# A change to a kernel

A Trainium2 kernel in raw Bass. Each change is traced through the code before it is run; then its result is given, and at the end why.

## The inputs

From the reference program:

~~~python
D_MODEL = 1024
BATCH = 1
SEQ = 2048
DEPTH = 1
DEC_BATCH = 1
DEC_SEQ = 32
PAST_LEN = 1024
CHUNK = 64
D_MIX = D_MODEL
ML_HEADS = 4
ML_DIM = 128
ML_WIDTH = ML_HEADS * ML_DIM
SB_HEADS = 8
SB_DIM = 64
SB_WIDTH = SB_HEADS * SB_DIM
Q_BLOCK = 128
D_FF = 2816
CONV_W = 3
EPS = 1e-6
SPLIT_SIZES = (ML_WIDTH, ML_WIDTH, ML_WIDTH, ML_WIDTH, ML_HEADS, ML_HEADS, SB_WIDTH, SB_WIDTH, SB_WIDTH)
D_IN = 4 * ML_WIDTH + 2 * ML_HEADS + 3 * SB_WIDTH
kernel_name = "hymba_mlstm_stickbreaking_convffn_step"
_drawn_inputs = setup_inputs
def setup_inputs(seed: int = 0) -> dict:
    key = jax.random.key(seed)
    ks = jax.random.split(key, 32)
    nrm = lambda k, shape: jax.random.normal(k, shape, jnp.float32)
    return {
        "x_prompt": nrm(ks[0], (BATCH, SEQ, D_MODEL)),
        "x_sample": nrm(ks[1], (DEC_BATCH, DEC_SEQ, D_MODEL)),
        "c_prompt": nrm(ks[2], (BATCH, D_MODEL)),
        "c_sample": nrm(ks[3], (DEC_BATCH, D_MODEL)),
        "state_mlstm_c": 0.1 * nrm(ks[4], (DEPTH, DEC_BATCH, ML_HEADS, ML_DIM, ML_DIM)),
        "state_mlstm_n": 0.5 * nrm(ks[5], (DEPTH, DEC_BATCH, ML_HEADS, ML_DIM)),
        "state_mlstm_m": 0.5 * nrm(ks[6], (DEPTH, DEC_BATCH, ML_HEADS)),
        "cache_sb_k": nrm(ks[7], (DEPTH, DEC_BATCH, PAST_LEN, SB_HEADS, SB_DIM)),
        "cache_sb_v": nrm(ks[8], (DEPTH, DEC_BATCH, PAST_LEN, SB_HEADS, SB_DIM)),
        "state_ffn_conv": nrm(ks[9], (DEPTH, DEC_BATCH, CONV_W - 1, 2 * D_FF)),
        "w_ada": 0.5 * D_MODEL ** -0.5 * nrm(ks[10], (DEPTH, D_MODEL, 6 * D_MODEL)),
        "b_ada": 0.01 * nrm(ks[11], (DEPTH, 6 * D_MODEL)),
        "norm1_w": 1.0 + 0.02 * nrm(ks[12], (DEPTH, D_MODEL)),
        "w_in": D_MODEL ** -0.5 * nrm(ks[13], (DEPTH, D_MODEL, D_IN)),
        "b_ig": 0.1 * nrm(ks[14], (DEPTH, ML_HEADS)),
        "b_fg": 3.0 + 0.5 * nrm(ks[15], (DEPTH, ML_HEADS)),
        "ml_norm_w": 1.0 + 0.02 * nrm(ks[16], (DEPTH, ML_HEADS, ML_DIM)),
        "sb_q_norm_w": 1.0 + 0.02 * nrm(ks[17], (DEPTH, SB_DIM)),
        "sb_k_norm_w": 1.0 + 0.02 * nrm(ks[18], (DEPTH, SB_DIM)),
        "sb_out_norm_w": 1.0 + 0.02 * nrm(ks[19], (DEPTH, SB_WIDTH)),
        "w_out": D_MIX ** -0.5 * nrm(ks[20], (DEPTH, D_MIX, D_MODEL)),
        "norm2_w": 1.0 + 0.02 * nrm(ks[21], (DEPTH, D_MODEL)),
        "w_up": D_MODEL ** -0.5 * nrm(ks[22], (DEPTH, D_MODEL, 2 * D_FF)),
        "w_conv": CONV_W ** -0.5 * nrm(ks[23], (DEPTH, CONV_W, 2 * D_FF)),
        "b_conv": 0.01 * nrm(ks[24], (DEPTH, 2 * D_FF)),
        "w_down": D_FF ** -0.5 * nrm(ks[25], (DEPTH, D_FF, D_MODEL)),
    }
def setup_inputs(seed=0):
    import zlib
    import numpy as np
    out = dict(_drawn_inputs(seed))
    spreads = {}
    factors = {'cache_sb_k': 4.362,
     'b_fg': 2.693,
     'ml_norm_w': 8.0,
     'sb_q_norm_w': 8.0,
     'sb_k_norm_w': 2.823,
     'sb_out_norm_w': 8.0,
     'norm2_w': 2.784,
     'b_conv': 8.0}
    for name, (base, spread) in spreads.items():
        noise = np.random.default_rng([zlib.crc32(name.encode()), seed]).standard_normal(out[name].shape)
        drawn = base * np.exp(spread * noise) if base else spread * noise
        out[name] = __import__('jax').numpy.asarray(drawn.astype(out[name].dtype))
    for name, factor in factors.items():
        out[name] = (out[name] * factor).astype(out[name].dtype)
    return out
~~~

## The kernel

This version passes the check below. Parts that the changes do not touch are left out, as marked.

~~~python
from contextlib import ExitStack
import numpy as np
import concourse.bass as bass
from concourse import mybir
F32 = mybir.dt.float32
F32R = mybir.dt.float32r
ACT = mybir.ActivationFunctionType
ALU = mybir.AluOpType
AX = mybir.AxisListType
P = 128
D = 1024
KD = D // P
SEQ, DEC, PAST = 2048, 32, 1024
NPT = SEQ // P
NT = NPT + 1
TOK = NT * P
MH, MD = 4, 128
SH, SD = 8, 64
# ... lines 19 to 32 left out
def at_least(eng, sem, value):
    if not (isinstance(value, int) and value <= 0):
        eng.wait_ge(sem, value)
def tok(t):
    return bass.ds(t * P, P)
class Kernel:
    def __init__(self, nc, ctx, dram):
        self.nc, self.ctx, self.d = nc, ctx, dram
        self.nsem, self.own = 0, []
    def sem(self, name):
        self.nsem += 1
        self.own.append(self.nc.alloc_semaphore(f"{name}_{self.nsem}"))
# ... lines 45 to 47 left out
        self.own = []
# ... lines 49 to 63 left out
class Turn:
    def __init__(self, t, j, q):
        self.t, self.j, self.q, self.u = t, j, q, j % 2
    def ahead(self, n):
        return Turn(self.t + n, (self.j + n) % 4, self.q + (self.j + n) // 4)
# ... lines 69 to 78 left out
def front(k, c, gc, dec):
# ... lines 80 to 85 left out
    NR, NW, NS, NB, NX = 2, 12, 3, 4, 3
    AHEAD = NW - KD
    BY_ACT = 4
# ... lines 89 to 119 left out
    with ExitStack() as s:
# ... lines 121 to 146 left out
        acc = psum(nc, s, "pacc", [P, NB, W5])
        R = psum(nc, s, "pR", [P, 4, W5])
        block = s.enter_context(nc.Block())
        ada = h_plain[1][:, :, 0:4 * W5]
        bias, rows = h_plain[0][0:2, 0, 0:4 * W5], h_plain[0][0:2, 1, 0:4 * W5]
        x = lambda t: xs[:, t % NX]
        junk = xs[:, NX]
        xT = lambda t: R[:, 2 * (t % 2):2 * (t % 2) + 2].rearrange("p b n -> p (b n)")
        which = lambda t: slice(int(t == NPT), int(t == NPT) + 1)
# ... lines 156 to 163 left out
        end_a, end_b, end_m, before = (row[0:1, 0:HN].rearrange("o (h n) -> o h n", n=NT) for row in (FG, AB, LF, W1))
# ... lines 165 to 229 left out
        def _(act):
            copy = lambda to, at: nc.scalar.activation(to, at, ACT.Copy)
            def spread(t):
# ... lines 233 to 236 left out
                nc.scalar.activation(st[:, t % NX, 1:2], st[:, t % NX, 0:1], ACT.Sqrt, bias=c["eps"][:],
                                     scale=1.0 / D).then_inc(std1_ready, 1)
# ... lines 239 to 249 left out
            def shift(t):
                act.wait_ge(x_turned, t + 1)
                act.wait_ge(scale1, 1)
                for kk in range(BY_ACT):
                    op = nc.scalar.activation(h_raw(t)[:, kk], xT(t)[:, kk * P:(kk + 1) * P], ACT.Identity,
                                              bias=c["mod"][:, kk, which(t)], scale=c["A1"][:, kk, which(t)])
                op.then_inc(act_part, 1)
                act.wait_ge(act_part, t + 1)
                act.wait_ge(dve_part, t + 1)
                copy(hH[:, :, tok(t)], h_raw(t)).then_inc(h_high, 1)
# ... lines 260 to 275 left out
            def std(m):
                act.wait_ge(reduced, m + 1)
                nc.scalar.activation(nst[:, m % 2, 1], nst[:, m % 2, 0], ACT.Sqrt, bias=c["eps"][:],
                                     scale=1.0 / SD).then_inc(std_ready, 1)
# ... lines 280 to 346 left out
        def _(dve):
# ... lines 348 to 353 left out
            def shift(t):
                dve.wait_ge(x_turned, t + 1)
                for kk in range(BY_ACT, KD):
                    op = v.tensor_scalar(h_raw(t)[:, kk], xT(t)[:, kk * P:(kk + 1) * P], c["A1"][:, kk, which(t)],
                                         c["mod"][:, kk, which(t)], ALU.mult, ALU.add)
                op.then_inc(dve_part, 1)
# ... lines 360 to 499 left out
        def _(pool):
            g_ = nc.gpsimd
            def split_low(q):
                pool.wait_ge(w_high, q + 1)
                g_.tensor_tensor(weight(q, 1), raw[:, q % NR], weight(q, 0).bitcast(F32), ALU.subtract).then_inc(w_low, 1)
            def low(t):
                pool.wait_ge(h_high, t + 1)
                to = hL[:, :, tok(t)] if t < NPT else hH[:, :, SEQ + DEC:SEQ + 2 * DEC]
                own = tok(t) if t < NPT else slice(SEQ, SEQ + DEC)
                g_.tensor_tensor(to, h_plain[1][:, :, own], hH[:, :, own].bitcast(F32), ALU.subtract).then_inc(h_low, 1)
            def store_gates():
# ... lines 511 to 514 left out
                pool.dma_start(d["gates_d"][:, SEQ + DEC:], pad[:]).then_inc(pad_stored, 16)
# ... lines 516 to 556 left out
            sel(out=pad[:], in_=pad[:], compare_op=ALU.is_ge, fill=FAR, base=-MH,
                pattern=[[0, P - DEC]], channel_multiplier=1).then_inc(rows_set, 1)
# ... lines 559 to 687 left out
def attention(k, c):
# ... lines 689 to 703 left out
    M = len(scored)
# ... lines 705 to 717 left out
    for u in range(len(names)):
        own = [m for m in range(M) if duo_of[m] == u]
# ... lines 720 to 724 left out
    before = lambda h: sum(items[n][0] == SAMPLE or items[n][1] < h for n in scored if items[n][0] != SAMPLE or h > 3)
# ... lines 726 to 736 left out
    with ExitStack() as s:
# ... lines 738 to 741 left out
        S = sbuf(nc, s, "aS", [P, RS, W5])
# ... lines 743 to 760 left out
        def blocks(n):
# ... lines 762 to 798 left out
        def _(sp):
# ... lines 800 to 821 left out
            def load_sample():
                own = tok(NPT)
                sp.dma_start(xq[:], d["proj_out"][5, own, :]).then_inc(past_k_in, 16)
                for x, g, cache, sem in ((xk, 6, "past_k", past_k_in), (vs, 3, "past_v", past_v_in)):
                    sp.dma_start(x[:, 0:NPB], d[cache].rearrange("(b p) n -> p b n", p=P)).then_inc(sem, 16)
                    sp.dma_start(x[:, NPB], d["proj_out"][g, own, :]).then_inc(sem, 16)
                sp.wait_ge(sample_set, 3)
                sp.dma_start(d["o_d"][SEQ + DEC:, :], blank[0:P - DEC]).then_inc(sample_stored, 16)
            def store(n):
# ... lines 831 to 836 left out
                else:
                    for j in range(4):
                        at = (4 * h + j) * SD
                        sp.dma_start(d["o_d"][SEQ:SEQ + DEC, at:at + SD],
                                     ofs[j * DEC:(j + 1) * DEC, h, j * SD:(j + 1) * SD]).then_inc(sample_stored, 16)
# ... lines 842 to 873 left out
        def _(act):
            def passing(n, m):
                act.wait_ge(z_ready, m + 1)
                at_least(act, left_ready, m - RB + 1)
                nc.scalar.activation(part(B, RB, n), part(Z, NZ, n), ACT.Sigmoid, scale=-1.0).then_inc(pass_ready, 1)
# ... lines 879 to 907 left out
        def _(dve):
            v = nc.vector
            def passed(n, m):
# ... lines 911 to 915 left out
                v.tensor_tensor_scan(buf[:, a:b][:, ::-1], part(B, RB, n)[:, ::-1], nought[:, 0:width(n)],
                                     buf[:, b:b + 1], ALU.mult, ALU.add).then_inc(left_ready, 1)
# ... lines 918 to 933 left out
            v.tensor_tensor(halves[:], c["ident"][:, 0:SD], c["ident"][:, SD:P], ALU.add).then_inc(nought_set, 1)
# ... lines 935 to 1038 left out
def mlstm_output_ffn(k, c, gc, dec):
# ... lines 1040 to 1056 left out
    parts_joined, down_joined = k.sems("sample_parts_joined", "down_parts_joined")
# ... lines 1058 to 1060 left out
    x1_stored = [k.sem("x1_stored0"), k.sem("x1_stored1")]
    h2_stored = [k.sem("h2_stored0"), k.sem("h2_stored1")]
    (squared, root_ready, inverse_ready, x1_scaled, x1_turned, h2_act, h2_dve) = k.sems(
        "x1_squared", "x1_root", "x1_inverse", "x1_scaled", "x1_turned", "h2_act_part", "h2_dve_part")
    BY_ACT = 4
    (gate_in, rows_in, summed, std_ready, rstd_ready, normed, weighted, y_ready, y_turned,
     y_high, y_low, mix_ready, gated, x1_ready) = k.sems(
# ... lines 1068 to 1070 left out
    WT = (SEQ + DEC) // NV
    KH = KD // 2
    WIDE, NARROW = 3 * WT, 2 * WT
# ... lines 1074 to 1082 left out
    blocks_in, b21_in = k.sems("h2_blocks_loaded", "b21_loaded")
# ... lines 1084 to 1093 left out
    t_ready, t_high, t_low, b_low = k.sems("h2_sums", "h2_sums_high", "h2_sums_low", "b_low")
# ... lines 1095 to 1110 left out
    HEAD, SLOTS, SUMS, U_AT, STD, LEFT, TAIL = 2272, 28896, 122080, 142560, 156416, 183040, 207616
    with ExitStack() as s:
# ... lines 1113 to 1115 left out
        with ExitStack() as over:
            xT = psum(nc, over, "exT", [P, D])
            yT = psum(nc, over, "eyT", [P, D])
            acc = psum(nc, over, "eacc", [P, 2, D])
# ... lines 1120 to 1127 left out
        blocks = placed(nc, "fblocks", HEAD, [P, KD, NARROW])
# ... lines 1129 to 1161 left out
        with ExitStack() as over:
# ... lines 1163 to 1165 left out
            mix = sbuf(nc, over, "emix", [P, 2, D])
            res = sbuf(nc, over, "ex", [P, 2, D])
            xn = sbuf(nc, over, "exn", [P, 2, D])
            h2 = sbuf(nc, over, "eh2", [P, 2, KD, P])
# ... lines 1170 to 1206 left out
        sample = lambda i: int(isinstance(i.t, int) and i.t == NPT)
        first = lambda i: isinstance(i.t, int) and i.t == 0
        final = Turn(NPT, NPT % 4, NPT // 4)
        def modulated(i, kk):
            return c["A2"][:, kk, sample(i):sample(i) + 1], c["mod"][:, 3 * KD + kk, sample(i):sample(i) + 1]
        def h2_free(eng, i):
            at_least(eng, h2_stored[i.u], 16 * (2 * i.q + i.j // 2))
        stdH, stdL = std[:, 0], std[:, 1]
        bank_sf, bank_sg, bank_a, bank_b, bank_c, bank_e = (up_acc[:, n, 0:WT] for n in range(6))
        T4, B11, T1, T2, B21, T3, B22 = range(7)
        hi = lambda n: right[:, n, 0]
        lo = lambda n: right[:, n, 1]
        plain = lambda n: right_plain[:, n, 1]
        f1, f2, g1, g2 = (raw[:, j, a * KH:(a + 1) * KH] for j in range(2) for a in range(2))
        fixed = lambda g: isinstance(g, int)
        F, G = range(2)
# ... lines 1223 to 1239 left out
        def _(sp):
# ... lines 1241 to 1248 left out
            def tile_slot(i):
# ... lines 1250 to 1259 left out
                if isinstance(i.t, int) and i.t == NPT - 1:
# ... lines 1261 to 1263 left out
                    sp.dma_start(blocks[:], d["h2_d"][:, :, WT:WIDE]).then_inc(blocks_in, 16)
# ... lines 1265 to 1276 left out
            def load_second(g, i):
                sp.wait_ge(w_low[G], g + 1)
                sp.dma_start(raw[:, G, KH:KD], d["w_up"].rearrange("(q p) n -> p q n", p=P)
                             [:, KH:KD, bass.ds(FF + i * P, P)]).then_inc(raw_in[G], 16)
            def store_sums(i):
                own = bass.ds(i, 1)
# ... lines 1283 to 1286 left out
            def load_sum(n, g, i):
                sp.wait_ge(done[("P5", "P6", "P7", "P3")[n]], g)
                own = bass.ds(i, 1)
                sp.dma_start(sums[:, n].bitcast(F32).rearrange("p a k e -> p (a k e)"),
                             d["sums_d"][own, n].rearrange("o p e -> p (o e)")).then_inc(sums_in[n // 2], 16)
            def store_wide(i):
                sp.wait_ge(act_ready, i + 1)
                own = bass.ds(i, 1)
# ... lines 1295 to 1299 left out
            def store_narrow(i):
                sp.wait_ge(act_ready, NF + i + 1)
                own = bass.ds(i, 1)
                full, rest = divmod(WIDE, P)
                at = P - rest
                sp.dma_start(d["act_d"][full, :, own, rest:].rearrange("p o e -> p (o e)"), V[:, 0, 0:at]).then_inc(act_stored, 16)
# ... lines 1306 to 1379 left out
            sp.wait_ge(t_ready, 4)
            sp.wait_ge(b_low, 3)
            stored_rows(TOK)
            sp.dma_start(late_blocks[:], d["h2_d"][:, :, WIDE + WT:SEQ + DEC]).then_inc(blocks_in, 16)
# ... lines 1384 to 1388 left out
            sp.dma_start(plain(B11), d["h2_d"][:, 0:KH, WIDE:WIDE + WT]).then_inc(h_in, 16)
# ... lines 1390 to 1394 left out
            sp.dma_start(plain(B21), d["h2_d"][:, KH:KD, WIDE:WIDE + WT]).then_inc(b21_in, 16)
# ... lines 1396 to 1416 left out
            sp.wait_ge(t_ready, 8)
            sp.wait_ge(b_low, 6)
# ... lines 1419 to 1431 left out
            for u in range(2):
                sp.wait_ge(x1_stored[u], 16 * len(range(u, NT, 2)))
# ... lines 1434 to 1457 left out
        def _(pool):
            def first_low_half(j):
                pool.wait_ge(w_high[j], 1)
                nc.gpsimd.tensor_tensor(upL[:, j], raw[:, j], upH[:, j].bitcast(F32), ALU.subtract).then_inc(w_low[j], 1)
# ... lines 1462 to 1469 left out
            def body(t, u, r, first):
                pool.wait_ge(h_ready, t + 1)
                pool.dma_start(d["h_d"][tok(t), :], H[:, u].rearrange("p h e -> p (h e)")).then_inc(stored[u], 16)
                if not (isinstance(t, int) and t == NPT):
                    pool.wait_ge(wo_high, t + 1)
                    at = bass.ds(t, 1)
                    nc.gpsimd.tensor_tensor(halves(wL)[:, at], wL_plain[:, at], halves(wH)[:, at].bitcast(F32),
                                            ALU.subtract).then_inc(wo_low, 1)
            tiles(pool, body)
            def store(i):
                pool.wait_ge(x1_ready, i.t + 1)
                pool.dma_start(d["x1_d"][tok(i.t), :], mix[:, i.u]).then_inc(x1_stored[i.u], 16)
# ... lines 1482 to 1486 left out
            def store_h2(i):
                pool.wait_ge(h2_act, i.t + 1)
                pool.wait_ge(h2_dve, i.t + 1)
                pool.dma_start(d["h2_d"][:, :, tok(i.t)], h2[:, i.u]).then_inc(h2_stored[i.u], 16)
            turns_of_four(pool, store)
            store_h2(final)
            for n in range(SWITCH - 1):
                store_y(n)
            for kk in range(0, NF, 2):
                pool.wait_ge(second_high, kk + 1)
                top, low = row(kk)
                nc.gpsimd.tensor_tensor(low, ring[:, kk % NR], top.bitcast(F32), ALU.subtract).then_inc(second_low[0], 1)
# ... lines 1499 to 1503 left out
        def _(act):
            def spread(i):
# ... lines 1506 to 1512 left out
                nc.scalar.activation(st[:, i.j, 2, 0:MH], st[:, i.j, 0, 0:MH], ACT.Sqrt, bias=c["eps"][:], scale=1.0 / MD)
                nc.scalar.activation(st[:, i.j, 2, MH:MH + 1], st[:, i.j, 0, MH:MH + 1], ACT.Sqrt, bias=c["eps"][:],
                                     scale=1.0 / W5).then_inc(std_ready, 1)
            def high(i):
                act.wait_ge(y_turned, i.t + 1)
                at_least(act, mix_ready, i.t - 1)
                nc.scalar.activation(yH[:, i.u], yT[:].rearrange("p (j e) -> p j e", e=P), ACT.Copy).then_inc(y_high, 1)
            def squares(i):
                act.wait_ge(x1_ready, i.t + 1)
                at_least(act, x1_scaled, i.t - 1)
                nc.scalar.activation(sq[:], mix[:, i.u], ACT.Square, accum_out=xst[:, i.u, 0:1]).then_inc(squared, 1)
                act.wait_ge(squared, i.t + 1)
                nc.scalar.activation(xst[:, i.u, 1:2], xst[:, i.u, 0:1], ACT.Sqrt, bias=c["eps"][:],
                                     scale=1.0 / D).then_inc(root_ready, 1)
            def scale_rows(i):
                act.wait_ge(inverse_ready, i.t + 1)
                at_least(act, x1_turned, i.t - 1)
                nc.scalar.activation(xn[:, i.u], mix[:, i.u], ACT.Copy, scale=xst[:, i.u, 2:3]).then_inc(x1_scaled, 1)
            def shift(i):
                act.wait_ge(x1_turned, i.t + 1)
                h2_free(act, i)
                for kk in range(BY_ACT):
# ... lines 1535 to 1548 stand in the diff
                    high_half(G, 0)
                if isinstance(i.t, int) and i.t == NPT - 3:
                    act.wait_ge(h_in, 16)
                    nc.scalar.activation(stdH, std_plain[:], ACT.Copy).then_inc(h_high, 1)
            copy = lambda to, at: nc.scalar.activation(to, at, ACT.Copy)
            def high_half(j, g, narrow=False):
                cols = slice(KH if narrow and j == G else 0, KD)
                act.wait_ge(raw_in[j], 16 * g + 16)
                if j == F:
                    at_least(act, done["P2"], g)
                    if not narrow:
                        at_least(act, done["SF"], g)
                else:
                    at_least(act, done["P4"], g)
                    if not narrow:
                        at_least(act, done["SG"], g)
                copy(upH[:, j, cols], raw[:, j, cols]).then_inc(w_high[j], 1)
            def high_sum(n, g):
                if n == 0:
                    at_least(act, sums_stored, 64 * g)
                act.wait_ge(sums_ready, 4 * g + n + 1)
                if n < 2:
                    at_least(act, done[("P5", "P6")[n]], g)
                copy(sums[:, n, 0], tmp[:, n] if n < 2 else sums_plain[:, n, 1]).then_inc(s_high, 1)
            def high_block(n, own):
                copy(hi(n), own).then_inc(b_high, 1)
            def high_t(n, count):
                act.wait_ge(t_ready, count)
                copy(hi(n), plain(n)).then_inc(t_high, 1)
            def seed_b(g, wide):
                act.wait_ge(done["P1"], g + 1)
                at_least(act, g_taken, 2 * g - 1 if wide else NF + g)
                copy(bank_b, bank_a).then_inc(seeded_b, 1)
            def take_e(g):
                act.wait_ge(done["P5"], g + 1)
                at_least(act, c12_taken, g)
                copy(E[:], bank_e).then_inc(e_taken, 1)
            def seed_c(g):
                act.wait_ge(done["P6"], g + 1)
                at_least(act, c12_taken, g)
                copy(bank_c, bank_b).then_inc(seeded_c, 1)
            def take_c11(g, at):
                act.wait_ge(done["P2"], g + 1)
                if not (fixed(g) and g == 0):
                    act.wait_ge(conv_done, 2 * g - 1)
                copy(U[:, F, at:at + WT], bank_a).then_inc(f_taken, 1)
            def take_c21(g, at):
# ... lines 1596 to 1598 left out
                copy(U[:, G, at:at + WT], bank_b).then_inc(g_taken, 1)
            def take_sf(g):
# ... lines 1601 to 1603 left out
                copy(U[:, F, 2:2 + WT], bank_sf).then_inc(f_taken, 1)
            def take_sg(g):
# ... lines 1606 to 1608 left out
                copy(U[:, G, 2:2 + WT], bank_sg).then_inc(g_taken, 1)
# ... lines 1610 to 1612 left out
            def wide_slot(g):
# ... lines 1614 to 1623 left out
                high_sum(3, g + 1)
                take_c21(g, 2 + WT)
                take_sg(g)
                high_half(G, g + 1)
            def narrow_slot(g, width):
# ... lines 1629 to 1631 left out
                seed_c(g)
                take_c11(g, 2)
                high_half(F, g + 1, True)
                take_c21(g, 2)
                high_half(G, g + 1, True)
            def first_high(kk):
                act.wait_ge(*first_row_in(kk))
                copy(row(kk)[0], row_plain(kk)).then_inc(row_high, 1)
            def act_high(n):
                at, w, t = act_of(n)
                act.wait_ge(act_in[n % 3], 16 * (n // 3) + 16)
                copy(at[:, 0, :, 0:w], acts_plain[n % 3][:, 1, :, 0:w]).then_inc(a_high, 1)
            act.preload_act_table_set("natural_log_exp_and_others")
            act.wait_ge(ones_ready, 4)
            def body(t, u, r, first):
                act.wait_ge(qkv_in[u], 48 * r + 48)
                if not first:
                    act.wait_ge(turned, t - 1)
                    act.wait_ge(u_ready, t - 1)
                nc.scalar.activation(ks[:, u], x[:, u, 1], ACT.Copy, scale=MD ** -0.5).then_inc(k_scaled, 1)
# ... lines 1652 to 1658 left out
                if not (isinstance(t, int) and t == NPT):
                    act.wait_ge(wo_in[u], 16 * r + 16)
                    at = bass.ds(t, 1)
                    nc.scalar.activation(halves(wH)[:, at], wL_plain[:, at], ACT.Copy).then_inc(wo_high, 1)
            tiles(act, body)
            for t in range(3):
                spread(Turn(t, t, 0))
# ... lines 1666 to 1700 stand in the diff
            seed_b(g, True)
            silu(g - 1, WIDE)
            take_e(g)
            seed_c(g)
            act.wait_ge(h_in, 32)
            high_block(B11, plain(B11))
            take_c11(g, 2 + WT)
            high_t(T1, 5)
            high_t(T2, 6)
            take_sf(g)
            high_half(F, NF, True)
            act.wait_ge(b21_in, 16)
            high_block(B21, plain(B21))
            act.wait_ge(done["P3"], NF)
            high_block(B22, late_blocks[:, KH:KD])
            take_c21(g, 2 + WT)
            high_t(T3, 7)
            high_t(T4, 8)
            take_sg(g)
            high_half(G, NF, True)
# ... lines 1721 to 1724 left out
            seed_c(g)
            take_c11(g, 2)
            high_half(F, g + 1, True)
            take_c21(g, 2)
            high_half(G, g + 1, True)
# ... lines 1730 to 1736 left out
            seed_c(g)
            take_c11(g, 2)
            high_half(F, g + 1, True)
# ... lines 1740 to 1761 left out
            for kk in range(NF):
# ... lines 1763 to 1767 left out
                copy(row(kk)[0], ring[:, kk % NR]).then_inc(second_high, 1)
# ... lines 1769 to 1771 left out
        def _(dve):
# ... lines 1773 to 1786 left out
            def low(i):
                dve.wait_ge(y_high, i.t + 1)
                at_least(dve, mix_ready, i.t - 1)
                own = slice(0, DEC if sample(i) else P)
                to = yH[:, i.u, :, DEC:2 * DEC] if sample(i) else yL[:, i.u]
                v.tensor_tensor(to, yT[:].rearrange("p (j e) -> p j e", e=P)[:, :, own], yH[:, i.u, :, own].bitcast(F32),
                                ALU.subtract).then_inc(y_low, 1)
            def gate_rows(i):
                count = 16 * (2 * i.q + i.j // 2)
                if first(i):
                    dve.wait_ge(gate_in, 32)
                dve.wait_ge(mix_ready, i.t + 1)
                at_least(dve, x1_stored[i.u], count)
                at_least(dve, x1_scaled, i.t - 1)
# ... lines 1801 to 1807 stand in the diff
                    v.tensor_tensor(own, own, gate[0:DEC, 1], ALU.mult).then_inc(gated, 1)
                else:
                    v.tensor_tensor(mix[:, i.u], acc[:, 1 - i.u], gate[:, 0], ALU.mult).then_inc(gated, 1)
                dve.wait_ge(gated, i.t + 1)
                v.tensor_tensor(mix[:, i.u], mix[:, i.u], res[:, i.u], ALU.add).then_inc(x1_ready, 1)
# ... lines 1813 to 1825 stand in the diff
                    v.tensor_tensor(stdL, std_plain[:], stdH.bitcast(F32), ALU.subtract).then_inc(h_low, 1)
            def invert(i):
                dve.wait_ge(root_ready, i.t + 1)
                v.reciprocal(xst[:, i.u, 2:3], xst[:, i.u, 1:2]).then_inc(inverse_ready, 1)
            def shift(i):
                dve.wait_ge(x1_turned, i.t + 1)
                h2_free(dve, i)
                for kk in range(BY_ACT, KD):
                    by, add = modulated(i, kk)
                    op = v.tensor_scalar(h2[:, i.u, kk], xT[:, kk * P:(kk + 1) * P], by, add, ALU.mult, ALU.add)
                op.then_inc(h2_dve, 1)
            def modulation():
                dve.wait_ge(mod_turned, 1)
                v.tensor_copy(c["mod"][:, 3 * KD:5 * KD], pm[:, 0:4 * KD].rearrange("p (j c) -> p j c", c=2)).then_inc(mod_ready, 1)
                dve.wait_ge(mod_ready, 1)
                v.tensor_scalar(c["A2"][:], c["mod"][:, 4 * KD:5 * KD, :], 1.0, None, ALU.add).then_inc(plus_one, 1)
# ... lines 1842 to 1850 stand in the diff
                v.tensor_tensor(lo(n), plain(n), hi(n).bitcast(F32), ALU.subtract).then_inc(t_low, 1)
            def low_half(j, g, cols=slice(0, KD)):
                dve.wait_ge(w_high[j], g + 1)
                v.tensor_tensor(upL[:, j, cols], raw[:, j, cols], upH[:, j, cols].bitcast(F32), ALU.subtract).then_inc(w_low[j], 1)
            def low_sum(n, g):
                dve.wait_ge(s_high, 4 * g + n + 1)
                own = tmp[:, n] if n < 2 else sums_plain[:, n, 1]
                v.tensor_tensor(sums[:, n, 1], own, sums[:, n, 0].bitcast(F32), ALU.subtract).then_inc(s_low, 1)
            def low_block(n, own, count):
                dve.wait_ge(b_high, count)
                v.tensor_tensor(lo(n), own, hi(n).bitcast(F32), ALU.subtract).then_inc(b_low, 1)
            def sum_one(g):
# ... lines 1863 to 1865 left out
                v.tensor_tensor(tmp[:, 0], g1, g2, ALU.add).then_inc(sums_ready, 1)
            def sum_two(g):
                dve.wait_ge(sums_ready, 4 * g + 1)
                at_least(dve, s_low, 4 * g - 2)
                v.tensor_tensor(tmp[:, 1], tmp[:, 0], f1, ALU.subtract).then_inc(sums_ready, 1)
            def sum_three(g):
                at_least(dve, done["P7"], g)
                at_least(dve, sums_stored, 64 * g)
                v.tensor_tensor(sums_plain[:, 2, 1], f1, g1, ALU.subtract).then_inc(sums_ready, 1)
            def sum_four(g):
                at_least(dve, done["P3"], g)
                dve.wait_ge(sums_ready, 4 * g + 2)
                v.tensor_tensor(sums_plain[:, 3, 1], f2, tmp[:, 1], ALU.subtract).then_inc(sums_ready, 1)
            def halves_of(narrow, at):
                return ((at, 0, SEQ - WIDE - WT), (LATE + 4, SEQ - WIDE - WT, WT)) if narrow else ((at, 0, WT),)
            def take_c22(g, at, narrow=False):
                dve.wait_ge(done["P7"], g + 1)
                dve.wait_ge(e_taken, g + 1)
                for to, a, b in halves_of(narrow, at):
                    op = v.tensor_tensor(U[:, G, to:to + b - a], bank_b[:, a:b], E[:, a:b], ALU.add)
                op.then_inc(c22_taken, 1)
            def take_c12(g, at, narrow=False):
                dve.wait_ge(done["P3"], g + 1)
                for to, a, b in halves_of(narrow, at):
                    op = v.tensor_tensor(U[:, F, to:to + b - a], bank_c[:, a:b], E[:, a:b], ALU.add)
                op.then_inc(c12_taken, 1)
            def taps(n, j, ft, ranges, base):
                tap = lambda m: cw[:, ft, m:m + 1].rearrange("p o m -> p (o m)")
                for at, u0, width in ranges:
                    v.tensor_scalar(V[:, j, at:at + width], U[:, j, u0:u0 + width], tap(0), cb[:, ft],
                                    ALU.mult, ALU.add).then_inc(first_tap, 1)
                for m, (at, u0, width) in enumerate(ranges):
                    dve.wait_ge(first_tap, base + m + 1)
                    v.scalar_tensor_tensor(out=V[:, j, at:at + width], in0=U[:, j, u0 + 1:u0 + 1 + width],
                                           scalar=tap(1), in1=V[:, j, at:at + width], op0=ALU.mult,
                                           op1=ALU.add).then_inc(second_tap, 1)
# ... lines 1902 to 1956 left out
            def first_low(kk):
                dve.wait_ge(row_high, kk + 1)
                top, low_ = row(kk)
                v.tensor_tensor(low_, row_plain(kk), top.bitcast(F32), ALU.subtract).then_inc(row_low, 1)
            def act_low(n):
# ... lines 1962 to 1964 left out
                v.tensor_tensor(to, acts_plain[n % 3][:, 1, :, 0:w], at[:, 0, :, 0:w].bitcast(F32),
                                ALU.subtract).then_inc(a_low, 1)
            def finish_tile(n):
# ... lines 1968 to 1970 left out
                if t == NPT:
                    v.tensor_copy(y2[0:w, b], down_acc[0:w, b]).then_inc(down_joined, 1)
                    dve.wait_ge(down_joined, n // NT * 2 + 1)
                    v.tensor_tensor(y2[0:w, b], y2[0:w, b], down_acc[DEC:2 * DEC, b], ALU.add).then_inc(down_joined, 1)
# ... lines 1975 to 1980 left out
                v.tensor_tensor(y2[0:w, b], y2[0:w, b], res2[0:w, b], ALU.add).then_inc(out_ready, 1)
            gates = lambda t: gc[:, bass.ds(t, 1)].rearrange("p o q h -> p (o q) h")
            def prepare(chunk):
# ... lines 1984 to 1991 left out
                v.tensor_tensor(DM[:], pD[:].rearrange("p (h e) -> p h e", e=P),
                                c["farc"][:].unsqueeze(1).to_broadcast([P, MH, P]), ALU.add).then_inc(dm_ready, 1)
# ... lines 1994 to 2010 left out
            def finish(chunk):
# ... lines 2012 to 2015 left out
                v.tensor_tensor(heads(state[:]), heads(state[:]), pairs(pT[:, 1:3]), ALU.add).then_inc(c_ready, 1)
# ... lines 2017 to 2030 left out
            def modulation_row(t):
                dve.wait_ge(mod_psum, t + 1)
                for e in range(2):
                    span = bass.ds(t * 2 * P + e * P, P)
                    op = v.tensor_tensor(mod_rows[:, span], pm[32 * e:32 * e + 2, e * P:(e + 1) * P], mod_rows[:, span], ALU.add)
                op.then_inc(mod_row, 1)
            def slot(chunk, nxt):
                prepare(nxt)
                if not (isinstance(chunk[0], int) and chunk[0] == 0):
# ... lines 2040 to 2045 left out
                for t in range(2):
                    norm(Turn(t, t, 0))
            dve.wait_ge(bias_in, 16)
            chunks(dve, lambda i: (prepare(i), weigh(i)), slot,
                   lambda i: (modulation_row(NPT - 1), first_norms(), decay(i), finish(i)))
            for t in range(2):
                low(Turn(t, t, 0))
# ... lines 2053 to 2083 stand in the diff
            v.memset(U[:, :, 0:2], 0.0).then_inc(history_set, 1)
# ... lines 2085 to 2091 stand in the diff
            sum_three(1)
            low_sum(2, 1)
            sum_four(1)
            low_sum(3, 1)
            dve.wait_ge(b_low, 3)
            dve.wait_ge(history_set, 1)
            conv_wide(0, 0, F)
# ... lines 2099 to 2101 left out
            low_half(G, g)
            conv_wide(g - 1, g - 1, G)
            product(g - 1, WIDE)
            dve.wait_ge(blocks_in, 32)
            dve.wait_ge(h_in, 32)
            dve.wait_ge(done["P5"], NF)
            v.tensor_tensor(plain(T1), late_blocks[:, 0:KH], plain(B11), ALU.subtract).then_inc(t_ready, 1)
            low_block(B11, plain(B11), 4)
            dve.wait_ge(done["P6"], NF)
            dve.wait_ge(t_ready, 5)
            v.tensor_tensor(plain(T2), late_blocks[:, KH:KD], plain(T1), ALU.subtract).then_inc(t_ready, 1)
            low_t(T1, 5, 6)
            take_c22(g, 2 + 2 * WT)
            low_half(F, NF)
            take_c12(g, 2 + 2 * WT)
            v.tensor_tensor(plain(T3), late_blocks[:, KH:KD], late_blocks[:, 0:KH], ALU.subtract).then_inc(t_ready, 1)
            dve.wait_ge(done["P4"], NF)
            dve.wait_ge(b21_in, 16)
            dve.wait_ge(t_ready, 6)
            v.tensor_tensor(plain(T4), plain(B21), plain(T2), ALU.subtract).then_inc(t_ready, 1)
            low_t(T2, 6, 8)
            conv_wide(g, g, F)
            low_block(B21, plain(B21), 5)
            low_t(T3, 7, 7)
            low_block(B22, late_blocks[:, KH:KD], 6)
# ... lines 2127 to 2131 left out
            low_half(G, g, second)
            low_half(F, g + 1)
# ... lines 2134 to 2171 left out
            for n in range(ND):
# ... lines 2173 to 2179 left out
                if n == SWITCH - 2:
                    for kk in range(1, NF, 2):
                        dve.wait_ge(second_high, kk + 1)
                        top, low_ = row(kk)
                        v.tensor_tensor(low_, ring[:, kk % NR], top.bitcast(F32), ALU.subtract).then_inc(second_low[1], 1)
# ... lines 2185 to 2187 left out
        def _(pe):
# ... lines 2189 to 2196 left out
            def tile_slot(i):
# ... lines 2198 to 2211 left out
                mm.then_inc(mix_ready, 1)
# ... lines 2213 to 2216 left out
            def turn_x1(i):
                pe.wait_ge(x1_scaled, i.t + 1)
                at_least(pe, h2_act, i.t)
                at_least(pe, h2_dve, i.t)
                for kk in range(KD):
                    mm = nc.tensor.transpose(xT[:, kk * P:(kk + 1) * P], xn[:, i.u, kk * P:(kk + 1) * P], c["ident"][:])
                mm.then_inc(x1_turned, 1)
# ... lines 2224 to 2233 left out
            ahead, behind = slice(0, KH), slice(KH, KD)
# ... lines 2235 to 2251 left out
            def p5(g, wide):
                sums_are_in(0, g, wide)
                at_least(pe, e_taken, g)
                three(bank_e, summed_weight(0), block_of(T1), True, done["P5"])
            def p6(g, wide):
                sums_are_in(1, g, wide)
                pe.wait_ge(seeded_b, g + 1)
                three(bank_b, summed_weight(1), block_of(T2), False, done["P6"])
            def p2(g):
                pe.wait_ge(seeded_b, g + 1)
                three(bank_a, weight(F, behind), block_of(B21), False, done["P2"])
            def p7(g, wide):
                sums_are_in(2, g, wide)
                pe.wait_ge(seeded_c, g + 1)
                three(bank_b, summed_weight(2), block_of(T3), False, done["P7"])
            def p3(g, wide):
                sums_are_in(3, g, wide)
# ... lines 2269 to 2274 left out
            def wide_pair(g):
# ... lines 2276 to 2278 left out
                p2(g)
# ... lines 2280 to 2284 left out
            def narrow_pair(g):
                p1(g, False)
                p5(g, False)
                p6(g, False)
                p2(g)
                p7(g, False)
                p3(g, False)
                p4(g)
            def seven(g, wide, b_lows, t_lows):
                pe.wait_ge(b_low, b_lows + 1)
# ... lines 2295 to 2304 stand in the diff
                p3(g, wide)
                pe.wait_ge(t_low, t_lows + 4)
                p4(g)
            def down(n):
                at, w, t = act_of(n)
                at_least(pe, down_gated, n - 1)
                pe.wait_ge(a_low, n + 1)
                for kk in range(NF):
# ... lines 2313 to 2317 left out
                    rows = 2 * DEC if t == NPT else P
# ... lines 2319 to 2360 left out
            def numerator(chunk):
# ... lines 2362 to 2368 left out
                elif isinstance(t, int) and t == 0:
# ... lines 2370 to 2379 left out
            def update(chunk):
                t, u, r = chunk
                pe.wait_ge(vw_ready, t + 1)
                if not (isinstance(t, int) and t == NPT):
# ... lines 2384 to 2399 left out
            pe.wait_ge(mod_row, NPT)
            for j in range(2 * KD):
                at = (3 * KD - NMOD + j) * P
                mm = t_.transpose(pm[:, 2 * j:2 * j + 2], mod_rows[:, at:at + P], c["ident"][0:2, 0:2])
            mm.then_inc(mod_turned, 1)
            turn_y(Turn(1, 1, 0))
            turns_of_four(pe, tile_slot)
# ... lines 2407 to 2413 stand in the diff
            seven(0, True, 0, 0)
            with pe.Fori(1, NF) as i:
                wide_pair(i)
            seven(NF, False, 3, 4)
            with pe.Fori(1, NF) as i:
                narrow_pair(NF + i)
            pe.wait_ge(h2_act, NT)
            pe.wait_ge(h2_dve, NT)
# ... lines 2422 to 2520 left out
~~~

## The check

Each version is built for the chip and then run in the instruction-level simulator with its race detector on. The run must end, and the outputs must be finite and agree with the reference within bounds. A version can fail by a data race, a semaphore race, a deadlock, NaN or inf, wrong values, a read of memory that it has not written, or a refusal by the build. The simulator fills memory that was never written with NaN and refuses most reads of bytes that still belong to an earlier tile. The race detector takes semaphore waits and drains, with what follows from them, as order. Queue order serves between TensorE's matmuls and transposes, except in the row-tile case below; on another engine it does not order a compute instruction's write after an earlier compute instruction's read, whatever the distance. It also counts as data races, when nothing orders them, two engines on one PSUM bank and 32-partition quadrant, reads included; two matmuls from different row tiles of one tiling mode into one bank and quadrant; and two Pool instructions in which different Q7 cores both read or both write the same 16 partitions, the cores being counted from each operand's start partition. A wait on an engine's compute instruction covers its earlier compute instructions. Most reads of SBUF or PSUM bytes last written under another tensor's name are refused, padding included.

## Change 1, to the kernel above

~~~diff
--- before.py
+++ after.py
@@ -1535,14 +1535,31 @@
                     by, add = modulated(i, kk)
                     op = nc.scalar.activation(h2[:, i.u, kk], xT[:, kk * P:(kk + 1) * P], ACT.Identity, bias=add, scale=by)
                 op.then_inc(h2_act, 1)
+            def shift_all(i):
+                act.wait_ge(x1_turned, i.t + 1)
+                h2_free(act, i)
+                for kk in range(KD):
+                    by, add = modulated(i, kk)
+                    op = nc.scalar.activation(h2[:, i.u, kk], xT[:, kk * P:(kk + 1) * P], ACT.Identity, bias=add, scale=by)
+                    if kk == BY_ACT:
+                        op.then_inc(h2_dve, 1)
+                op.then_inc(h2_act, 1)
             def tile_slot(i):
+                if sample(i):
+                    act.wait_ge(mix_ready, NT)
+                    at_least(act, x1_stored[i.u], 16 * (i.t // 2))
+                    at_least(act, x1_scaled, i.t - 1)
+                    copy(mix[0:DEC, i.u], acc[0:DEC, 1 - i.u]).then_inc(parts_joined, 1)
+                    act.wait_ge(blocks_in, 16)
+                    high_block(B11, blocks[:, 0:KH, 0:WT])
+                    high_t(T1, 1)
                 if i.within(2):
                     high(i.ahead(2))
                 squares(i)
                 if i.within(3):
                     spread(i.ahead(3))
                 scale_rows(i)
-                if not first(i):
+                if not first(i) and not sample(i):
                     shift(i.ahead(-1))
                 if isinstance(i.t, int) and i.t == NPT - 4:
                     high_half(F, 0)
@@ -1666,35 +1683,32 @@
             for t in range(2):
                 high(Turn(t, t, 0))
             turns_of_four(act, tile_slot)
-            act.wait_ge(blocks_in, 16)
-            act.wait_ge(mix_ready, NT)
-            high_block(B11, blocks[:, 0:KH, 0:WT])
-            high_t(T1, 1)
             high_sum(0, 0)
             high_t(T2, 2)
-            high_sum(1, 0)
-            shift(final)
             high_block(B21, blocks[:, KH:KD, 0:WT])
             act.wait_ge(gated, NT)
             seed_b(0, True)
+            high_sum(1, 0)
+            shift_all(final.ahead(-1))
             high_t(T3, 4)
             high_sum(2, 0)
+            shift_all(final)
+            seed_c(0)
             high_block(B22, blocks[:, KH:KD, WT:])
             high_sum(3, 0)
             high_t(T4, 3)
-            act.preload_act_table_set("silu_and_others")
-            seed_c(0)
             for u in range(2):
                 act.wait_ge(h2_stored[u], 16 * len(range(u, NT, 2)))
+            take_c11(0, 2 + WT)
+            high_half(F, 1)
             take_e(0)
-            take_c11(0, 2 + WT)
             take_sf(0)
-            high_half(F, 1)
             for n in range(4):
                 high_sum(n, 1)
             take_c21(0, 2 + WT)
             take_sg(0)
             high_half(G, 1)
+            act.preload_act_table_set("silu_and_others")
             with act.Fori(1, NF - 1) as i:
                 wide_slot(i)
             g = NF - 1
@@ -1801,7 +1815,6 @@
                 dve.wait_ge(res_in[i.u], count + 16)
                 if sample(i):
                     own = mix[0:DEC, i.u]
-                    v.tensor_copy(own, acc[0:DEC, 1 - i.u]).then_inc(parts_joined, 1)
                     dve.wait_ge(parts_joined, 1)
                     v.tensor_tensor(own, own, acc[DEC:2 * DEC, 1 - i.u], ALU.add).then_inc(parts_joined, 1)
                     dve.wait_ge(parts_joined, 2)
@@ -1813,13 +1826,15 @@
             def tile_slot(i):
                 if i.within(2):
                     norm(i.ahead(2))
+                if sample(i):
+                    first_sum()
                 gate_rows(i)
                 if i.within(2):
                     low(i.ahead(2))
-                if isinstance(i.t, int) and i.t == NPT:
-                    first_sum()
+                if sample(i):
+                    low_block(B11, b_first[0], 1)
                 invert(i)
-                if not first(i):
+                if not first(i) and not sample(i):
                     shift(i.ahead(-1))
                 if isinstance(i.t, int) and i.t == NPT - 2:
                     dve.wait_ge(h_high, 1)
@@ -1842,9 +1857,11 @@
                 dve.wait_ge(plus_one, 1)
                 v.tensor_tensor(c["A2"][:], c["A2"][:], c["norm2"][:].unsqueeze(2).to_broadcast([P, KD, 2]),
                                 ALU.mult).then_inc(scale_ready, 1)
+            b_first = (blocks[:, 0:KH, 0:WT], blocks[:, KH:KD, 0:WT], blocks[:, KH:KD, WT:])
             def first_sum():
                 dve.wait_ge(blocks_in, 16)
-                v.tensor_tensor(plain(T1), blocks[:, 0:KH, WT:], blocks[:, 0:KH, 0:WT], ALU.subtract).then_inc(t_ready, 1)
+                dve.wait_ge(mix_ready, NT)
+                v.tensor_tensor(plain(T1), blocks[:, 0:KH, WT:], b_first[0], ALU.subtract).then_inc(t_ready, 1)
             def low_t(n, high, ready):
                 dve.wait_ge(t_high, high)
                 dve.wait_ge(t_ready, ready)
@@ -2053,31 +2070,31 @@
                 if t == 0:
                     modulation()
             turns_of_four(dve, tile_slot)
-            b_first = (blocks[:, 0:KH, 0:WT], blocks[:, KH:KD, 0:WT], blocks[:, KH:KD, WT:])
             second = slice(KH, KD)
             dve.wait_ge(t_ready, 1)
             v.tensor_tensor(plain(T2), b_first[2], plain(T1), ALU.subtract).then_inc(t_ready, 1)
             for u in range(2):
                 dve.wait_ge(x1_stored[u], 16 * len(range(u, NT, 2)))
-            low_block(B11, b_first[0], 1)
+            dve.wait_ge(x1_scaled, NT)
             sum_one(0)
             low_t(T1, 1, 2)
             low_sum(0, 0)
+            low_block(B21, b_first[1], 2)
             sum_two(0)
             dve.wait_ge(t_ready, 2)
             v.tensor_tensor(plain(T4), b_first[1], plain(T2), ALU.subtract).then_inc(t_ready, 1)
             low_t(T2, 2, 3)
             low_sum(1, 0)
-            shift(final)
-            low_block(B21, b_first[1], 2)
             v.tensor_tensor(plain(T3), b_first[2], blocks[:, 0:KH, WT:], ALU.subtract).then_inc(t_ready, 1)
             sum_three(0)
-            sum_four(0)
             low_t(T3, 3, 4)
             low_sum(2, 0)
+            dve.wait_ge(x1_turned, NT)
+            sum_four(0)
             low_block(B22, b_first[2], 3)
             low_sum(3, 0)
             low_t(T4, 4, 3)
+            low_half(F, 1)
             dve.wait_ge(consts_in, 48)
             for u in range(2):
                 dve.wait_ge(h2_stored[u], 16 * len(range(u, NT, 2)))
@@ -2085,7 +2102,6 @@
             take_c22(0, 2 + 2 * WT)
             sum_one(1)
             sum_two(1)
-            low_half(F, 1)
             low_sum(0, 1)
             low_sum(1, 1)
             take_c12(0, 2 + 2 * WT)
@@ -2295,10 +2311,12 @@
                 p1(g, wide)
                 pe.wait_ge(t_low, t_lows + 1)
                 p5(g, wide)
+                pe.wait_ge(b_low, b_lows + 2)
+                p2(g)
+                if wide:
+                    turn_x1(final)
                 pe.wait_ge(t_low, t_lows + 2)
                 p6(g, wide)
-                pe.wait_ge(b_low, b_lows + 2)
-                p2(g)
                 pe.wait_ge(t_low, t_lows + 3)
                 p7(g, wide)
                 pe.wait_ge(b_low, b_lows + 3)
@@ -2407,7 +2425,6 @@
             pe.wait_ge(h_low, 1)
             std_f(0)
             std_g(0)
-            turn_x1(final)
             pe.wait_ge(gated, NT)
             for bank in (bank_b, bank_c):
                 nc.tensor.matmul(bank, upH[:, F, 0], stdH[:, 0], start=True, stop=True, skip_group_check=True)
~~~

### Trace

1. Hunks in order.
 - ACT: new `shift_all` (xT slices 0..7 to h2, increments `h2_dve` at kk 4 and `h2_act` at kk 7). The sample slot now copies acc to mix (`parts_joined`) and does B11 and T1 highs; `shift` is skipped for the sample.
 - ACT tail: reordered; `shift_all` for tiles 15 and 16, `seed_c`, `take_c11`, `high_half(F, 1)` earlier, table preload later.
 - DVE `gate_rows`: its acc copy is removed.
 - DVE `tile_slot`: `first_sum` before `gate_rows`, `low_block(B11)` before `invert`, no shift for the sample.
 - DVE `first_sum`: waits `mix_ready` NT; `b_first` moved up.
 - DVE tail: waits on `x1_scaled` and `x1_turned` added, `shift(final)` gone, `low_block(B21)`, `sum_three` and `low_half(F, 1)` moved.
 - PE: `p2` before `p6`, `turn_x1(final)` inside `seven` when wide, and removed from its old place.

2. Tile coverage of h2. DVE shifts tiles 0..14 in slots 1..15; ACT's `shift` covers the same tiles. `final.ahead(-1)` is Turn(15, 3, 3), u = 1, and `final` is Turn(16, 0, 4), u = 0. `h2_dve` reaches 15 + 2 = 17 = NT, and `h2_act` does too. Pool's `store_h2(15)` needs 16 on both; the kk 7 increment on `h2_act` covers all eight ACT writes. Every tile is written once.

3. Can ACT's increment on `h2_dve` stand in for DVE's fifteenth? `shift_all` for 15 waits `x1_turned` 16, raised by `turn_x1(15)`, which waits `h2_dve` 15. Only DVE can have supplied those, so ACT's sixteenth is ordered. The seventeenth follows `x1_turned` 17, behind `h2_dve` 16. No wait has two possible sources.

4. h2 and xT reuse. `h2_free` for tile 15 asks 16·(6+1) = 112, the seven stores of tiles 1..13; for 16 it asks 128, the eight of 0..14. `turn_x1(final)` overwrites xT after `h2_act` 16, which follows the last kk 7 read. DVE no longer reads xT for these tiles, so dropping its share removes a party.

5. The acc copy. For the sample u = 0, so source is acc[0:32, 1] and target mix[0:32, 0]. ACT waits `mix_ready` 17, `x1_stored[0]` 16·8 = 128 (tiles 0..14) and `x1_scaled` 15. The last covers ACT's own reads of mix for tile 14, including `squares`; the store follows DVE's write through `x1_ready`. DVE waits `parts_joined` 1 before reading acc[32:64], then increments to 2 itself. DVE's possible overlap in PSUM is `shift(14)`, on xT, other banks. A ScalarE read of PSUM into SBUF in fp32 is legal by the Trainium skill's PSUM page. Closed.

6. Does the sample slot deadlock? ACT: copy, B11 high, then `high_t(T1, 1)` waits `t_ready` 1. DVE's `first_sum` needs only `blocks_in` and `mix_ready` and stands before `gate_rows`, where DVE waits for ACT's copy. Had `first_sum` stayed after it, the waits would still have run forward. `low_block(B11, ..., 1)` needs `b_high` 1, already issued. `invert` needs `squares(16)`, after `x1_ready` 17. `high(16)` was issued in slot 14, so `mix_ready` 17 needs nothing from ACT's slot 16 in the printed lines.

7. SBUF overlays. right is 7·2·4·416·4 = 93184 bytes, and 28896 + 93184 = 122080 = SUMS. The 20480 bytes to 142560 hold tmp (4096) and sums (16384). The old DVE code wrote tmp in `sum_one(0)` after all `x1_stored`, with `b_high` 1 implying ACT's `scale_rows(16)` was over. B11 high now precedes `scale_rows(16)`, so that implication is lost. Is it replaced? Yes: `dve.wait_ge(x1_scaled, NT)` stands directly before `sum_one(0)`.

8. The old `shift(final)` on DVE also supplied `x1_turned` 17 before `sum_three` and `sum_four`. Now only `sum_four` has it. If the addresses run tmp, sums 0..3 and mix, res, xn from SUMS, tmp falls on mix[0], sums 0 on mix[1], sums 1 and 2 on res, and sums 3 at 138464 exactly on xn[0]. That fits both new waits: `sum_three` touches res, consumed before `x1_ready` 17, and `sum_four` touches the xn that the last transpose reads. The placement lines are left out, so this is only consistent, not shown. On ACT `high_sum(3, 0)` follows `shift_all(final)`, also behind `x1_turned` 17.

9. B11, T1, B21, T3 lie below 122080 and are written earlier than before. Weights and y are protected by `mix_ready` 17. Whether the gate rows lie under B11 or T1 is in omitted lines, and the early writes precede `gate_rows(16)`; this stays a residual risk.

10. Counts. `t_ready`: T1 1, T2 2, T4 3, T3 4; `t_high`: T1, T2, T3, T4; `low_t` calls (1,2), (2,3), (3,4), (4,3) agree. `b_high`: B11, B21, B22, and PE's `b_low` 1, 2, 3 match p1, p2, and the wait after p7. Sums stay in order 0..3 on both engines.

11. Tail cycle, g = 0. PE: p1, p5 (t_low 1, s_low 1), p2 (b_low 2, seeded_b), `turn_x1(final)` (x1_scaled 17, h2_act and h2_dve 16), p6. ACT: sum 0, T2, B21, `seed_b` after P1, sum 1, `shift_all(15)` on `x1_turned` 16 from PE's earlier work. DVE reaches B21's low after sum 0 and does not wait on the final turn until after `low_sum(2, 0)`, whose high ACT issues before `shift_all(final)`. ACT then waits P6, which needs T2 and sum 1 lows, both earlier on DVE. B22 and sum 3 follow. No loop.

12. DVE's `x1_stored` wait needs Pool's x1 store of tile 16, while h2 tile 15 is now shifted only after `sum_one(0)`. Would Pool wait for h2 first? `store(i)` begins with the x1 wait and DMA; the following lines are omitted, but anything in them for tile 15 comes behind that DMA in slot 16. Closed as far as printed.

13. PSUM for the moved transposes. The old code ran `std_f(0)`, `std_g(0)` before `turn_x1(final)`, and acc banks only after `gated`; so sf and sg cannot share xT, while a, b, c, e wait on acc's release. xT, yT and acc fill eight banks, up_acc uses six. `turn_x1(final)` after p1, p5, p2 thus clears bits only in xT's banks. p2 adds to bank_a after `seeded_b`, so bank_b holds P1 alone before P6.

14. `seven(NF, False, 3, 4)` also takes p2 before p6. It needs b_low 5, from `low_block(B21, ..., 5)`, issued for g = NF−1; nothing printed between it and p2 waits on P6 of NF. `take_c11` still follows P2.

15. U and E. `take_c11(0)`, `high_half(F, 1)` and `take_e(0)` stay behind both `h2_stored` waits. DVE's `low_half(F, 1)` has none before it, but waits `w_high[F]` 2, raised behind ACT's. `high_half` waits P2 and SF before replacing the F weights. `f_taken` order c11, sf is unchanged.

16. Weighing. No printed line gives a failure. The riskiest new accesses are `sum_one(0)` and `sum_four(0)` over mix and xn, closed by the `x1_scaled` and `x1_turned` waits at NT. What remains is the omitted placement of the gate rows under B11 or T1, which would be a data race. The forecast is a pass.

Verdict before the run: it passes the check (chance of passing: 77 in 100).

### Result

The version passed the check. It also gave the right result on a Trainium2 chip.

## Why change 1 passed

A near version failed with a data race:

~~~text
RaceCondition: Single-core race (core 0)
READ(exn) without proper synchronization with prior op WRITE(fsums_plain) which is DVE instruction #1407, but this READ is only synchronized with DVE instructions through #1401.
Prior Instruction I-19192 : DVE TensorTensor wait:S[weight_sums_237]>=2 out=[dt.float32@fsums_plain_set+3584:[[4096, 128], [1, 512]]] in=[dt.float32@fraw_set+512:[[2048, 128], [1, 512]], dt.float32@fsum_plain_set+512:[[1024, 128], [1, 512]]] op=AluOpType.subtract  update:S[weight_sums_237]++1
[cut]
~~~

From that version to this one:

~~~diff
--- before.py
+++ after.py
@@ -2088,7 +2088,8 @@
             v.tensor_tensor(plain(T3), b_first[2], blocks[:, 0:KH, WT:], ALU.subtract).then_inc(t_ready, 1)
             sum_three(0)
-            sum_four(0)
             low_t(T3, 3, 4)
             low_sum(2, 0)
+            dve.wait_ge(x1_turned, NT)
+            sum_four(0)
             low_block(B22, b_first[2], 3)
             low_sum(3, 0)
~~~

The tightest place is `sum_four(0)`. It writes `sums_plain[:, 3, 1]`, whose bytes overlap the `xn` that `turn_x1(final)` transposes. Before change 1, DVE's `shift(final)` stood ahead of `sum_three(0)` and `sum_four(0)`, and its `dve.wait_ge(x1_turned, i.t + 1)` asked for 17. The change gives that shift to ACT and moves `turn_x1(final)` into `seven`, behind p1, p5 and p2. The replacement on DVE is `dve.wait_ge(x1_turned, NT)` directly before `sum_four(0)`; the increment on the last transpose covers all eight reads.

The near version lacked that wait and ran `sum_four(0)` before `low_t(T3, 3, 4)`. Its message gives READ(exn) against a DVE write at `fsums_plain_set+3584`. That is 3·1024 + 512, so slot 3, second half; the subtract waiting on `weight_sums_237` >= 2 is `sum_four(0)`. The reader is not named; likely it is `turn_x1(final)`.

`sum_one(0)` has the matching guard, `dve.wait_ge(x1_scaled, NT)`. No run shows its removal.

The deciding rule is the stated race detector's: semaphore waits make order, and PE and DVE share no queue. The Trainium skill likewise says engines run in parallel unless a semaphore stands between them, so the unguarded overlap would be a chip hazard too; the near version was not run on a chip.

The trace in hindsight. Step 8 decided it: the lost DVE shift, the overlap of sums 3 with `xn[0]`, and the new wait. Recounted with tmp first, sums 3 starts at 122080 + 4096 + 12288 = 138464. That layout rested on left-out placement lines; the message confirms the overlap of the two names, though not the base addresses. Step 7 rightly gave the same care to `x1_scaled`. One statement in step 1 is false: it lists `sum_three` among the moved DVE lines, but `sum_three(0)` is unchanged context in the diff and the line that moved is `sum_four(0)`; step 8 does place the new wait correctly before `sum_four`. Step 9's doubt over gate rows under B11 or T1 is settled for the simulator by the pass; the chip run gave the right result but does not by itself prove order. Steps 12 and 13 also leaned partly on omitted lines.

To carry over. When work moves from one engine to another, list the waits that left with it and check every later write on the old engine into memory those waits protected, especially where buffers of two phases overlap.
